# Smaller gelu and weight batches in the expert loop, with a shared list of batch edges for the scalar and vector engines

A Trainium2 kernel in raw Bass, reviewed for correctness before it was run.

## The reference

~~~python
import math
import jax, jax.numpy as jnp
from jax import lax
import numpy as np
D_MODEL = 1024
BATCH = 1
SEQ = 256
DEPTH = 2
N_A_LAYERS = DEPTH // 2
N_B_LAYERS = DEPTH - N_A_LAYERS
EPS = 1e-6
N_ADA = 6
MLSTM_HEADS = 4
MLSTM_QK_DIM = D_MODEL // (2 * MLSTM_HEADS)
MLSTM_V_DIM = D_MODEL // MLSTM_HEADS
MLSTM_CHUNK = 64
GATE_SOFTCAP = 15.0
MLSTM_QK_W = MLSTM_HEADS * MLSTM_QK_DIM
MLSTM_V_W = MLSTM_HEADS * MLSTM_V_DIM
MLSTM_PROJ = 2 * MLSTM_QK_W + MLSTM_V_W + D_MODEL + 2 * MLSTM_HEADS
FOX_HEADS = 8
FOX_HEAD_DIM = D_MODEL // FOX_HEADS
Q_BLOCK = 128
PEER_HEADS = 8
PEER_KEYS = 128
PEER_EXPERTS = PEER_KEYS * PEER_KEYS
PEER_QUERY_DIM = 256
PEER_HALF = PEER_QUERY_DIM // 2
PEER_TOPK = 16
PEER_TOKEN_CHUNK = 128
kernel_name = "yoco_mlstm_fox_peer_adaln"
F32 = jnp.float32
def _ada_rmsnorm(x, gain, shift, scale):
    xf = x.astype(F32)
    xf = xf * lax.rsqrt(jnp.mean(xf * xf, axis=-1, keepdims=True) + EPS) * gain.astype(F32)
    return (xf * (1.0 + scale[:, None, :]) + shift[:, None, :]).astype(x.dtype)
def _head_rms(t, gain):
    tf = t.astype(F32)
    tf = tf * lax.rsqrt(jnp.mean(tf * tf, axis=-1, keepdims=True) + EPS) * gain.astype(F32)
    return tf.astype(t.dtype)
def _softcap(z):
    return GATE_SOFTCAP * jnp.tanh(z / GATE_SOFTCAP)
def _mlstm_chunk_step(carry, inp):
    C, n, m = carry
    q, k, v, ig, lf = inp
    L = q.shape[2]
    causal = jnp.tril(jnp.ones((L, L), dtype=bool))
    b = jnp.cumsum(lf, axis=-1)
    d_log = jnp.where(causal, b[..., :, None] - b[..., None, :] + ig[..., None, :], -jnp.inf)
    inter = b + m[..., None]
    m_t = jnp.maximum(inter, jnp.max(d_log, axis=-1))
    w = jnp.exp(d_log - m_t[..., None])
    a_inter = jnp.exp(inter - m_t)
    s = jnp.einsum('bhtd,bhsd->bhts', q, k) * w
    num = a_inter[..., None] * jnp.einsum('bhtd,bhde->bhte', q, C) + jnp.einsum('bhts,bhse->bhte', s, v)
    den = a_inter * jnp.einsum('bhtd,bhd->bht', q, n) + jnp.sum(s, axis=-1)
    h = num / jnp.maximum(jnp.abs(den), jnp.exp(-m_t))[..., None]
    b_last = b[..., -1]
    g = b_last[..., None] - b + ig
    m_new = jnp.maximum(b_last + m, jnp.max(g, axis=-1))
    w_s = jnp.exp(g - m_new[..., None])
    decay = jnp.exp(b_last + m - m_new)
    C_new = decay[..., None, None] * C + jnp.einsum('bhs,bhsd,bhse->bhde', w_s, k, v)
    n_new = decay[..., None] * n + jnp.einsum('bhs,bhsd->bhd', w_s, k)
    return (C_new, n_new, m_new), h
def _mlstm(xn, w_in, b_i, b_f, h_gain, w_out):
    B, S, _ = xn.shape
    H, DQK, DV, L = MLSTM_HEADS, MLSTM_QK_DIM, MLSTM_V_DIM, MLSTM_CHUNK
    NC = S // L
    p = xn @ w_in
    o1 = MLSTM_QK_W
    o2 = o1 + MLSTM_QK_W
    o3 = o2 + MLSTM_V_W
    o4 = o3 + D_MODEL
    o5 = o4 + H
    q = p[..., :o1].reshape(B, S, H, DQK).astype(F32) * (DQK ** -0.5)
    k = p[..., o1:o2].reshape(B, S, H, DQK).astype(F32)
    v = p[..., o2:o3].reshape(B, S, H, DV).astype(F32)
    o_gate = jax.nn.sigmoid(p[..., o3:o4])
    ig = _softcap(p[..., o4:o5].astype(F32) + b_i.astype(F32))
    lf = jax.nn.log_sigmoid(_softcap(p[..., o5:].astype(F32) + b_f.astype(F32)))
    def to_chunks(t):
        return t.reshape(B, NC, L, H, t.shape[-1]).transpose(1, 0, 3, 2, 4)
    def gate_chunks(t):
        return t.reshape(B, NC, L, H).transpose(1, 0, 3, 2)
    init = (jnp.zeros((B, H, DQK, DV), F32), jnp.zeros((B, H, DQK), F32), jnp.zeros((B, H), F32))
    _, h = lax.scan(_mlstm_chunk_step, init,
                    (to_chunks(q), to_chunks(k), to_chunks(v), gate_chunks(ig), gate_chunks(lf)))
    h = h.transpose(1, 0, 3, 2, 4).reshape(B, S, H, DV)
    h = _head_rms(h, h_gain.reshape(H, DV)).reshape(B, S, D_MODEL).astype(xn.dtype)
    return (o_gate * h) @ w_out
def _shared_kv(x, cs, ada_w, ada_b, norm_g, w_kv, b_f, k_gain):
    B, S, _ = x.shape
    mod = cs @ ada_w.astype(F32) + ada_b.astype(F32)
    sh, sc = jnp.split(mod, 2, axis=-1)
    xn = _ada_rmsnorm(x, norm_g, sh, sc)
    p = xn @ w_kv
    k = _head_rms(p[..., :D_MODEL].reshape(B, S, FOX_HEADS, FOX_HEAD_DIM), k_gain)
    v = p[..., D_MODEL:2 * D_MODEL].reshape(B, S, FOX_HEADS, FOX_HEAD_DIM)
    log_f = jax.nn.log_sigmoid(p[..., 2 * D_MODEL:].astype(F32) + b_f.astype(F32))
    f_cum = jnp.cumsum(log_f, axis=1).transpose(0, 2, 1)
    return k.transpose(0, 2, 1, 3), v.transpose(0, 2, 1, 3), f_cum
def _fox(xn, w_qo, q_gain, w_out, k, v, f_cum):
    B, S, _ = xn.shape
    p = xn @ w_qo
    q = _head_rms(p[..., :D_MODEL].reshape(B, S, FOX_HEADS, FOX_HEAD_DIM), q_gain).transpose(0, 2, 1, 3)
    o_gate = jax.nn.sigmoid(p[..., D_MODEL:])
    scale = FOX_HEAD_DIM ** -0.5
    outs = []
    for blk in range(S // Q_BLOCK):
        lo, hi = blk * Q_BLOCK, (blk + 1) * Q_BLOCK
        logits = jnp.einsum('bhqd,bhkd->bhqk', q[:, :, lo:hi], k[:, :, :hi]).astype(F32) * scale
        logits = logits + f_cum[:, :, lo:hi, None] - f_cum[:, :, None, :hi]
        mask = jnp.arange(hi)[None, :] <= jnp.arange(lo, hi)[:, None]
        probs = jax.nn.softmax(jnp.where(mask, logits, -jnp.inf), axis=-1)
        outs.append(jnp.einsum('bhqk,bhkd->bhqd', probs.astype(v.dtype), v[:, :, :hi]))
    att = jnp.concatenate(outs, axis=2).transpose(0, 2, 1, 3).reshape(B, S, D_MODEL)
    return (o_gate * att) @ w_out
def _peer(xn, wq, subkeys, u, v):
    B, S, D = xn.shape
    tokens = xn.reshape(B * S // PEER_TOKEN_CHUNK, PEER_TOKEN_CHUNK, D)
    K = PEER_TOPK
    def chunk(xc):
        T = xc.shape[0]
        q = (xc @ wq).reshape(T, PEER_HEADS, 2, PEER_HALF)
        s = jnp.einsum('thpd,pkd->thpk', q, subkeys).astype(F32)
        s_top, i_top = lax.top_k(s, K)
        cand_s = (s_top[:, :, 0, :, None] + s_top[:, :, 1, None, :]).reshape(T, PEER_HEADS, K * K)
        cand_i = (i_top[:, :, 0, :, None] * PEER_KEYS + i_top[:, :, 1, None, :]).reshape(T, PEER_HEADS, K * K)
        best_s, pos = lax.top_k(cand_s, K)
        idx = jnp.take_along_axis(cand_i, pos, axis=-1)
        gate = jax.nn.softmax(best_s, axis=-1)
        u_sel = jnp.take(u, idx, axis=0)
        act = jax.nn.gelu(jnp.einsum('thkd,td->thk', u_sel, xc).astype(F32), approximate=False)
        v_sel = jnp.take(v, idx, axis=0)
        return jnp.einsum('thk,thkd->td', (gate * act).astype(v.dtype), v_sel)
    return lax.map(chunk, tokens).reshape(B, S, D)
def setup_inputs(seed: int = 0) -> dict:
    key = jax.random.key(seed)
    ks = jax.random.split(key, 26)
    D = D_MODEL
    s = D ** -0.5
    def nrm(k, shape, scale):
        return jax.random.normal(k, shape, F32) * scale
    def gain(k, shape):
        return 1.0 + 0.02 * jax.random.normal(k, shape, F32)
    return {
        "x": nrm(ks[0], (BATCH, SEQ, D), 1.0),
        "c": nrm(ks[1], (BATCH, D), 1.0),
        "ada_w": nrm(ks[2], (DEPTH, D, N_ADA * D), s),
        "ada_b": nrm(ks[3], (DEPTH, N_ADA * D), 0.02),
        "mix_norm": gain(ks[4], (DEPTH, D)),
        "ffn_norm": gain(ks[5], (DEPTH, D)),
        "a_w_in": nrm(ks[6], (N_A_LAYERS, D, MLSTM_PROJ), s),
        "a_b_i": nrm(ks[7], (N_A_LAYERS, MLSTM_HEADS), 0.1),
        "a_b_f": 3.0 + 3.0 * jax.random.uniform(ks[8], (N_A_LAYERS, MLSTM_HEADS), F32),
        "a_h_norm": gain(ks[9], (N_A_LAYERS, D)),
        "a_w_out": nrm(ks[10], (N_A_LAYERS, D, D), s),
        "kv_ada_w": nrm(ks[11], (D, 2 * D), s),
        "kv_ada_b": nrm(ks[12], (2 * D,), 0.02),
        "kv_norm": gain(ks[13], (D,)),
        "kv_w": nrm(ks[14], (D, 2 * D + FOX_HEADS), s),
        "kv_b_f": 2.0 + 0.5 * jax.random.normal(ks[15], (FOX_HEADS,), F32),
        "kv_k_norm": gain(ks[16], (FOX_HEAD_DIM,)),
        "b_w_qo": nrm(ks[17], (N_B_LAYERS, D, 2 * D), s),
        "b_q_norm": gain(ks[18], (N_B_LAYERS, FOX_HEAD_DIM)),
        "b_w_out": nrm(ks[19], (N_B_LAYERS, D, D), s),
        "peer_wq": nrm(ks[20], (DEPTH, D, PEER_HEADS * PEER_QUERY_DIM), s),
        "peer_subkeys": nrm(ks[21], (DEPTH, 2, PEER_KEYS, PEER_HALF), PEER_HALF ** -0.5),
        "peer_u": nrm(ks[22], (DEPTH, PEER_EXPERTS, D), s),
        "peer_v": nrm(ks[23], (DEPTH, PEER_EXPERTS, D), PEER_HEADS ** -0.5),
    }
def reference(x, c, ada_w, ada_b, mix_norm, ffn_norm, a_w_in, a_b_i, a_b_f, a_h_norm, a_w_out,
              kv_ada_w, kv_ada_b, kv_norm, kv_w, kv_b_f, kv_k_norm, b_w_qo, b_q_norm, b_w_out,
              peer_wq, peer_subkeys, peer_u, peer_v):
    cs = jax.nn.silu(c.astype(F32))
    k_sh = v_sh = f_cum = None
    for l in range(DEPTH):
        mod = cs @ ada_w[l].astype(F32) + ada_b[l].astype(F32)
        sh1, sc1, g1, sh2, sc2, g2 = jnp.split(mod, N_ADA, axis=-1)
        xn = _ada_rmsnorm(x, mix_norm[l], sh1, sc1)
        if l < N_A_LAYERS:
            y = _mlstm(xn, a_w_in[l], a_b_i[l], a_b_f[l], a_h_norm[l], a_w_out[l])
        else:
            j = l - N_A_LAYERS
            y = _fox(xn, b_w_qo[j], b_q_norm[j], b_w_out[j], k_sh, v_sh, f_cum)
        x = x + (g1[:, None, :] * y.astype(F32)).astype(x.dtype)
        xn = _ada_rmsnorm(x, ffn_norm[l], sh2, sc2)
        y = _peer(xn, peer_wq[l], peer_subkeys[l], peer_u[l], peer_v[l])
        x = x + (g2[:, None, :] * y.astype(F32)).astype(x.dtype)
        if l == N_A_LAYERS - 1:
            k_sh, v_sh, f_cum = _shared_kv(x, cs, kv_ada_w, kv_ada_b, kv_norm, kv_w, kv_b_f, kv_k_norm)
    return x
_drawn_inputs = setup_inputs
def setup_inputs(seed=0):
    import zlib
    import numpy as np
    out = dict(_drawn_inputs(seed))
    spreads = {}
    factors = {'a_b_i': 8.0,
     'a_h_norm': 3.208,
     'kv_ada_b': 4.393,
     'kv_norm': 6.573,
     'kv_k_norm': 7.718,
     'b_q_norm': 8.0}
    for name, (base, spread) in spreads.items():
        noise = np.random.default_rng([zlib.crc32(name.encode()), seed]).standard_normal(out[name].shape)
        drawn = base * np.exp(spread * noise) if base else spread * noise
        out[name] = __import__('jax').numpy.asarray(drawn.astype(out[name].dtype))
    for name, factor in factors.items():
        out[name] = (out[name] * factor).astype(out[name].dtype)
    return out
~~~

## The kernel before

This version passed the check below.

Parts that the change does not touch are left out, as marked.

~~~python
from contextlib import ExitStack
import concourse.bass as bass
from concourse import mybir
F32 = mybir.dt.float32
F32R = mybir.dt.float32r
U32 = mybir.dt.uint32
ALU = mybir.AluOpType
ACT = mybir.ActivationFunctionType
AX = mybir.AxisListType
P = 128
D = 1024
DC = D // P
T = 256
G = T // P
EPS = 1e-6
NEG = -1e30
LOWEST = -3.0e38
N_ADA = 6
ML_H = 4
ML_DK = D // (2 * ML_H)
ML_DV = D // ML_H
CAP = 15.0
FX_H = 8
FX_D = D // FX_H
PR_H = 8
PR_KEYS = 128
PR_EXPERTS = PR_KEYS * PR_KEYS
PR_K = 16
PR_ROWS = 2 * PR_H
SEL = PR_H * PR_K
WCOLS = 512
MODS = 2 * N_ADA * DC + 2 * DC
# ... lines 33 to 35 left out
KV_SH = 2 * N_ADA * DC
KV_SC = KV_SH + DC
MIX_NORM, FFN_NORM, KV_NORM, H_NORM, K_NORM, Q_NORM = 0, 2 * DC, 4 * DC, 5 * DC, 6 * DC, 6 * DC + 1
GAINS = 6 * DC + 2
# ... lines 40 to 45 left out
class Chip:
    def __init__(self, nc, ctx):
        self.nc = nc
        sb = lambda name, shape, dt=F32: ctx.enter_context(nc.sbuf_tensor(name, shape, dt))
# ... lines 50 to 57 left out
        self.pair = [ctx.enter_context(nc.psum_tensor(f"pair{k}", [P, 1024], F32)) for k in range(4)]
        self.bank = [self.pair[k // 2][:, (k % 2) * 512:(k % 2 + 1) * 512] for k in range(8)]
class Phase:
# ... lines 61 to 68 left out
    def sb(self, name, shape, dt=F32):
        return self.ctx.enter_context(self.nc.sbuf_tensor(f"{self.tag}_{name}", shape, dt))
    def sem(self, name):
        self.sems.append(self.nc.alloc_semaphore(f"{self.tag}_{name}"))
# ... lines 73 to 77 left out
VECTOR = "vector"
FEATURES = "features"
GROUP = "group"
class Project:
    def __init__(self, ph, slots, blocks, order):
        self.slots, self.blocks = slots, blocks
        self.loaded = [ph.sem(f"w_loaded{k}") for k in range(len(slots))]
        self.done = ph.sem("projected")
        self.rank = {unit: n for n, unit in enumerate(order)}
        self.last = {}
        for n, (name, _) in enumerate(order):
            self.last[name] = n + 1
        self.turn, self.before, users = {}, {}, {}
        for name, (_, _, _, slot) in blocks.items():
            self.turn[name] = len(users.setdefault(slot, []))
            self.before[name] = users[slot][-1] if users[slot] else None
            users[slot].append(name)
# ... lines 95 to 129 left out
class AdaSum:
    def __init__(self, ph, chip, mats, slots, slot_of):
        self.chip, self.mats, self.slots, self.slot_of = chip, mats, slots, slot_of
        self.loaded = [ph.sem(f"ada_loaded{n}") for n in range(len(slots))]
        self.added = ph.sem("ada_added")
        self.turn = [slot_of[:n].count(slot) for n, slot in enumerate(slot_of)]
        self.before = [max([m for m in range(n) if slot_of[m] == slot], default=None) for n, slot in enumerate(slot_of)]
    def load(self, eng, first, count):
        for n in range(first, first + count):
            m, k = divmod(n, DC)
            w, col, _ = self.mats[m]
            if self.before[n] is not None:
                eng.wait_ge(self.added, self.before[n] + 1)
            eng.dma_start(self.slots[self.slot_of[n]], w.rearrange("(p k) n -> p k n", k=DC)[:, k, col:col + D]
                          ).then_inc(self.loaded[self.slot_of[n]], 16)
    def add(self, eng, first, count):
        for n in range(first, first + count):
            m, k = divmod(n, DC)
            acc, factor, src = self.mats[m][2], self.chip.cs[:, k:k + 1], self.slots[self.slot_of[n]]
            eng.wait_ge(self.loaded[self.slot_of[n]], 16 * (self.turn[n] + 1))
            if k == 0:
                eng.tensor_scalar(acc, src, factor, None, ALU.mult).then_inc(self.added, 1)
            else:
                eng.wait_ge(self.added, n)
                eng.scalar_tensor_tensor(out=acc, in0=src, scalar=factor, in1=acc, op0=ALU.mult, op1=ALU.add
                                         ).then_inc(self.added, 1)
class Behind:
    def __init__(self, pieces, shift):
        self.pieces, self.shift = pieces, shift
        self.at = next(pieces) + shift
    def upto(self, at):
        while self.at is not None and self.at <= at:
            tile = next(self.pieces, "end")
            self.at = None if tile == "end" else at + 1 if tile is None else tile + self.shift
class GateRow:
    def __init__(self, ph, chip, diag, banks):
        self.chip, self.diag, self.banks = chip, diag, banks
        self.diag_done, self.spread, self.done = (ph.sem(n) for n in ("gate_diag_done", "gate_spread", "gate_row_done"))
    def dve(self, eng, gate):
        for c in range(DC):
            eng.tensor_scalar(self.diag[:, c * P:(c + 1) * P], self.chip.ident[:, :],
                              self.chip.mod[:, gate + c:gate + c + 1], None, ALU.mult).then_inc(self.diag_done, 1)
    def pe(self, eng, i):
        eng.wait_ge(self.diag_done, DC * (i + 1))
        for half in range(2):
            mm = eng.matmul(self.banks[half][:, :], self.chip.ones[:, :], self.diag[:, half * 512:(half + 1) * 512],
                            start=True, stop=True)
        mm.then_inc(self.spread, 1)
    def act(self, eng, i, row, pair):
        eng.wait_ge(self.spread, i + 1)
        eng.activation(row[:, :], pair[:, :], ACT.Copy).then_inc(self.done, 1)
def network(nc, chip, a, out):
    U_SLOTS = 8
    V_SLOTS = 10
    LAG = 12
    BATCH = 8
    DIAGS = 16
    LAYERS = 2
    GROUPS = LAYERS * G
    N = GROUPS * SEL
    PAIRS = PR_H // 2
    PER = 2 * PR_K
    BLOCKS = GROUPS * PAIRS
    NEAR_AT = 32
    ACT_SHIFT, DVE_SHIFT, POOL_SHIFT = 5, 14, 14 + U_SLOTS
    u_rows = a["peer_u"].rearrange("l e d -> (l e) d")
    v_rows = a["peer_v"].rearrange("l e d -> (l e) d")
    wi, wk, wq = a["a_w_in"][0], a["kv_w"], a["b_w_qo"][0]
    qk_cols, v_cols = ML_H * ML_DK, ML_H * ML_DV
    GATES = 2 * qk_cols + v_cols + D
    with ExitStack() as ctx:
        ph = Phase(nc, ctx, "net")
        bank, pair, x = chip.bank, chip.pair, chip.x
        acc = (pair[0], pair[1])
        work = ph.sb("work", [P, 6 * D])
        A, B, C, Dw, E, F = (work[:, n * D:(n + 1) * D] for n in range(6))
        u_all, v_all = ph.sb("u", [P, U_SLOTS * D]), ph.sb("v", [P, V_SLOTS * D])
        ub = [u_all[:, n * D:(n + 1) * D] for n in range(U_SLOTS)]
        vb = [v_all[:, n * D:(n + 1) * D] for n in range(V_SLOTS)]
        kT = ph.sb("kT", [P, FX_H, T])
        v = ph.sb("values", [P, G, D])
        sc0 = ph.sb("sc", [P, 2 * D])
        spare = ph.sb("spare", [P, 4 * T])
        x_tok = ph.sb("x_tok", [P, D])
        cols = ph.sb("cols", [P, 4 * N])
        row_ffn, row_mix = ph.sb("row_ffn", [P, D]), ph.sb("row_mix", [P, D])
        diags = ph.sb("diags", [P, DIAGS * P])
        diag = [diags[:, k * P:(k + 1) * P] for k in range(DIAGS)]
        flat = kT[:, :, :].rearrange("p h t -> p (h t)")
        weight_slots = [part.rearrange("p (c n) -> p c n", c=DC) for part in (
            u_all[:, 0:4 * D], v_all[:, 0:4 * D], v_all[:, 4 * D:8 * D], ph.sb("w0", [P, 4 * D])[:, :],
            ph.sb("w1", [P, 4 * D])[:, :])]
        blocks = {"k": (wi, qk_cols, FEATURES, 0), "q": (wi, 0, FEATURES, 1),
                  "v0": (wi, 2 * qk_cols, GROUP, 2), "v1": (wi, 2 * qk_cols + WCOLS, GROUP, 3),
                  "o0": (wi, 2 * qk_cols + v_cols, GROUP, 4), "o1": (wi, 2 * qk_cols + v_cols + WCOLS, GROUP, 0),
                  "out0": (a["a_w_out"][0], 0, GROUP, 1), "out1": (a["a_w_out"][0], WCOLS, GROUP, 2)}
        wide = [f"wq{n}" for n in range(4)] + [f"vec{n}" for n in range(8)]
        for n in range(4):
            blocks[f"wq{n}"] = (a["peer_wq"][0], n * WCOLS, GROUP, 3 + n % 2)
        for n in range(8):
            blocks[f"vec{n}"] = (a["ada_w"][1], G1 * D + n * WCOLS, VECTOR, 3 + n % 2)
        CHAIN = ("K0", "K1", "Q0", "Q1", "V0", "V1", "O0", "O1", "OUT0", "OUT1", "WQ0", "WQ1", "WQ2", "WQ3")
        source = [(wk, 0), (wk, 1), (wq, 0), (wq, 1), (wk, 2), (wk, 3), (wq, 2), (wq, 3), (a["b_w_out"][0], 0),
                  (a["b_w_out"][0], 1)] + [(a["peer_wq"][1], n) for n in range(4)]
        for g in range(G):
            for n, name in enumerate(CHAIN):
                blocks[f"{name}/{g}"] = (source[n][0], source[n][1] * WCOLS, GROUP, 3 + n % 2)
        FIRST = [(0, 0), (0, 1), (1, 0), (1, 1), (0, 2), (0, 3), (1, 2), (1, 3)]
# ... lines 238 to 242 left out
        VECTORS = 8
        so = [v_all[:, (8 + g) * D:(9 + g) * D] for g in range(G)]
        ada_slots = [src[:, n * D:(n + 1) * D] for src in (u_all, v_all) for n in range(8)] + so
        ada = AdaSum(ph, chip, [(a["ada_w"][0], 0, sc0[:, 0:D]), (a["ada_w"][0], D, sc0[:, D:2 * D]),
                                (a["ada_w"][0], 2 * D, cols[:, 0:D]), (a["ada_w"][0], 3 * D, cols[:, D:2 * D]),
                                (a["ada_w"][0], 4 * D, sc0[:, 0:D]), (a["ada_w"][0], 5 * D, sc0[:, D:2 * D]),
                                (a["ada_w"][1], D, row_ffn[:, :]), (a["ada_w"][1], 0, B[:, :]),
# ... lines 250 to 252 left out
        ADA = 80
# ... lines 254 to 262 left out
        xT = work[:, 2 * D:4 * D].rearrange("p (g c t) -> p g c t", g=G, c=DC)
        dot, act, w = (cols[:, n * N:(n + 1) * N] for n in range(3))
        idx = cols[:, 3 * N:4 * N].rearrange("p (i k) -> p i k", i=BLOCKS).bitcast(U32)
        row = flat[0:1, 0:2 * WCOLS]
        sc = [part.rearrange("p (r k) -> p r k", k=PR_KEYS) for part in (sc0[:, :], v[:, :, :].rearrange("p g d -> p (g d)"))]
# ... lines 268 to 284 left out
        posf = ph.sb("posf", [P, 2, 2, PR_K])
        key = ph.sb("key", [P, 2, PER])
        gate = ph.sb("gate", [P, BLOCKS, 2, PR_K])
        gsum = ph.sb("gsum", [P, 2])
        wf = ph.sb("wf", [P, DC, FX_H])
# ... lines 290 to 320 left out
        v_in = [ph.sem(f"v_in{k}") for k in range(V_SLOTS)]
        copied, tok_turned, dot_done, gelu_done, w_done, diag_done, summed = (
            ph.sem(n) for n in ("x_copied", "tok_turned", "dot_done", "gelu_done", "w_done", "weight_diag_done",
                                "summed"))
        row_done, vec_ps = ph.sem("row_done"), ph.sem("vec_ps")
# ... lines 326 to 340 left out
        NORM = {(0, 0, 1): 0, (0, 1, 1): 1, (0, 0, 2): 2, (0, 1, 2): 3,
                (1, 0, 1): 4, (1, 0, 2): 5, (1, 1, 1): 6, (1, 1, 2): 7}
        RANK = {(0, g, j): r for r, (g, j) in enumerate(FIRST)}
        RANK.update({(1, g, j): 8 + 4 * g + j for g in range(G) for j in range(4)})
        QUERY_AT = {2: 1, 3: 3, 4: 6, 5: 12, 6: 18, 7: 24}
        ROW_AT, VEC_AT, VEC_EVERY = 34, 40, 9
        VEC_END = VEC_AT + VEC_EVERY * (VECTORS - 1) + 3
        START = [SEL * (g + 1) for g in range(G)]
        BATCHES = [2, 4]
        WIDTH = [P, 2 * P]
        before = [0, BATCHES[0]]
        END = [39, 46]
        WQ_EVERY = 3
        AUX = bank[7]
# ... lines 355 to 388 left out
        def _(eng):
# ... lines 390 to 435 left out
            def gather(rows, n, slot, landed):
                i, k = divmod(n, PER)
                eng.indirect_dma_start(slot, None, rows,
                                       bass.IndirectOffsetOnAxis(ap=idx[:, i, k:k + 1], axis=0)).then_inc(landed, 16)
# ... lines 440 to 442 left out
            for n in range(N + LAG):
                if n < N:
                    if n % PER == 0:
                        eng.wait_ge(idx_done, n // PER + 1)
                    if n >= U_SLOTS:
                        eng.wait_ge(dot_done, n - U_SLOTS + 1)
                    behind.upto(n)
                    gather(u_rows, n, ub[n % U_SLOTS], u_in[n % U_SLOTS])
# ... lines 451 to 459 left out
        def _(eng):
            def turn(dst, src):
                for c in range(DC):
                    mm = eng.transpose(dst[:, c * P:(c + 1) * P], src[:, c * P:(c + 1) * P], chip.ident[:, :])
                return mm
            def column_sums(src, first, count, to):
                for j in range(count):
                    mm = eng.matmul(to[:, j:j + 1], src[:, (first + j) * P:(first + j + 1) * P], chip.ones[:, 0:1],
                                    start=True, stop=True)
                mm.then_inc(ada_ps, 1)
# ... lines 470 to 501 left out
            eng.wait_ge(mod_ready, 1)
            for n, src in enumerate((ai, em)):
                for g in range(G):
                    at = 96 + (n * G + g) * ML_H
# ... lines 506 to 544 left out
            for half in range(2):
                eng.matmul(pair[1][:, half * 512:(half + 1) * 512], chip.ones[:, :], cols[:, half * 512:(half + 1) * 512],
                           start=True, stop=False)
                mm = eng.matmul(pair[1][:, half * 512:(half + 1) * 512], chip.ones[0:1, :],
                                gate_bias[:, half * 512:(half + 1) * 512], start=False, stop=True)
            mm.then_inc(row_ps, 1)
            eng.wait_ge(cols_done, 2)
            column_sums(cols, DC, DC, AUX[:, 2 * DC:3 * DC])
            pj.whole(eng, "o0", 0, bank[1], C)
            eng.wait_ge(ml_evac, 8)
# ... lines 555 to 575 left out
            def query(r, name, src, half):
                if r >= 2 and half == 0:
                    eng.wait_ge(q_copied, r - 1)
                pj.part(eng, name, FIRST[r][0] if r < 8 else 0, bank[6 + r % 2], src, half)
# ... lines 580 to 677 left out
            def chain(g):
# ... lines 679 to 723 left out
                def score(b):
                    row_bank, sc_b = batch_banks(b)
                    n = before[g] + b
                    if b >= 2:
                        eng.wait_ge(y_done, n - 1)
                    for i, h in enumerate(batch_heads(g, b)):
                        at = slice(i * width, (i + 1) * width)
                        eng.matmul(row_bank[:, at], chip.ident[0:FX_H, h:h + 1].to_broadcast([FX_H, P]), Fr[:, 0:width],
                                   start=True, stop=True)
# ... lines 733 to 743 left out
                def attend(b):
                    n = before[g] + b
                    eng.wait_ge(pT_done, n + 1)
                    y_ps, half = batch_banks(b)[1], (b % 2) * 512
                    for i, h in enumerate(batch_heads(g, b)):
                        for j in range(width // P):
                            mm = eng.matmul(y_ps[:, i * P:(i + 1) * P],
# ... lines 751 to 823 left out
            for n in range(N):
                q, k = divmod(n, SEL)
                eng.wait_ge(v_in[n % V_SLOTS], 16 * (n // V_SLOTS + 1))
                eng.wait_ge(diag_done, n + 1)
                if k == 0 and q >= 2:
                    eng.wait_ge(x_ffn, q - 1)
                for half in range(2):
                    at = slice(half * 512, (half + 1) * 512)
                    mm = eng.matmul(acc[q % 2][:, at], diag[n % DIAGS][:, :], vb[n % V_SLOTS][:, at],
                                    start=(k == 0), stop=(k == SEL - 1))
# ... lines 834 to 836 left out
        def _(eng):
# ... lines 838 to 856 left out
            def scale(i, g):
                eng.wait_ge(root_done, i + 1)
                eng.activation((A, B)[g if i < 4 else 0], x[:, g, :], ACT.Copy, scale=ss[:, i:i + 1]).then_inc(xs_done, 1)
            def evacuate(dst, src, coef, shift, first, count):
                for c in range(first, first + count):
                    done = eng.activation(dst[:, c * P:(c + 1) * P], src[:, c * P:(c + 1) * P], ACT.Identity,
                                          scale=coef[:, c:c + 1], bias=chip.mod[:, shift + c:shift + c + 1])
                return done
            def exponent(i):
                eng.wait_ge(diff_done, i + 1)
                eng.activation(gate[:, i, :, :], gate[:, i, :, :], ACT.Exp).then_inc(exp_done, 1)
            for g in range(G):
                eng.wait_ge(x_in[g], 16)
# ... lines 870 to 959 left out
            def copy_tokens(layer, g):
                eng.wait_ge(tok_turned, layer * (G + 1) + g + 1)
                if layer:
                    eng.wait_ge(dot_done, SEL * (g + 1) + NEAR_AT)
                    eng.wait_ge(tok_near, g + 2)
                eng.activation(x_tok[:, :], pair[2][:, :], ACT.Copy).then_inc(copied, 1)
            def copy_half(half, copied):
                eng.wait_ge(tok_turned, 2 + half)
                eng.wait_ge(dot_done, NEAR_AT)
                eng.wait_ge(tok_near, 1)
                eng.activation(x_tok[:, half * 512:(half + 1) * 512], AUX[:, :], ACT.Copy).then_inc(copied, 1)
# ... lines 971 to 979 left out
            copy_scores(1, sc[0], 1)
            exponent(0)
            def near_tokens(q):
                eng.wait_ge(copied, q + 1)
# ... lines 984 to 1008 left out
            def vectors():
                yield ROW_AT + 6
                eng.wait_ge(ada_ps, 9)
                rows.act(eng, 0, row_ffn, pair[2])
                for u in range(VECTORS):
                    yield VEC_AT + VEC_EVERY * u + 1
# ... lines 1015 to 1019 left out
                yield VEC_END + 6
                rows.act(eng, 1, row_mix, pair[2])
            def chain(g):
                s, e = START[g], START[g] + END[g]
                width = WIDTH[g]
                first, second = NORM[1, g, 1], NORM[1, g, 2]
                yield s + 2
                eng.wait_ge(x_ffn, g + 1)
                square(first, g)
                near_tokens(g + 1)
                yield s + 5
                scale(first, g)
                yield s + 7
                eng.wait_ge(x_turned, first + 1)
                for half in (1, 0):
                    if half == 0:
# ... lines 1036 to 1064 left out
                def soft(b):
                    n, half = before[g] + b, (b % 2) * 512
                    eng.wait_ge(max_done, n + 1)
                    if b >= 2:
                        eng.wait_ge(pT_ps, n - 1)
                    for i, h in enumerate(batch_heads(g, b)):
                        at = slice(half + i * width, half + (i + 1) * width)
                        done = eng.activation(B[:, at], A[:, at], ACT.Exp, bias=nmax[:, h:h + 1],
                                              accum_out=rsum[:, h:h + 1])
# ... lines 1074 to 1098 left out
                    take(3)
                yield e + 1
                eng.wait_ge(y_turned, g + 1)
                eng.activation(B, pair[2][:, :], ACT.Copy).then_inc(yT_done, 1)
                yield e + 7
                eng.wait_ge(x_mix, G + g + 1)
                square(second, g)
                yield e + 10
                scale(second, g)
                yield e + 12
                eng.wait_ge(x_turned, second + 1)
                evacuate(C, pair[2], coef_ffn[1], mod_col(1, SH2), DC // 2, DC // 2).then_inc(xn_done, 1)
                yield e + 14
                copy_tokens(1, g)
                for j in range(5):
                    r, at = 8 + 4 * g + j, e + 13 + WQ_EVERY * j
                    if j >= 1:
                        yield at + 1
                        copy_turned(r - 1)
                    if j < 4:
                        yield at + 2
                        copy_query(r, f"WQ{j}/{g}", 0)
                    if j >= 1:
                        yield at + 3
                        eng.wait_ge(idx_done, 4 + 8 * g)
                        copy_scores(r - 1, sc[0], j - 1)
                if g == 1:
                    yield e + 14 + 5 * WQ_EVERY
                    rows.act(eng, 2, row_ffn, pair[2])
            def everything():
                yield from first_queries()
                yield from vectors()
                yield from chain(0)
                yield from chain(1)
                yield START[1] + SEL + 2
                eng.wait_ge(x_ffn, G + 1)
                near_tokens(3)
            behind = Behind(everything(), ACT_SHIFT)
            EACH = PER // BATCH
            for b in range(N // BATCH):
                at = slice(b * BATCH, (b + 1) * BATCH)
                eng.wait_ge(dot_done, BATCH * (b + 1))
                eng.activation(act[:, at], dot[:, at], ACT.Gelu).then_inc(gelu_done, 1)
                if b % EACH == EACH // 2 and b // EACH + 1 < BLOCKS:
                    exponent(b // EACH + 1)
                eng.wait_ge(w_done, b + 1)
                for n in range(b * BATCH, (b + 1) * BATCH):
                    if n >= DIAGS:
                        eng.wait_ge(summed, n - DIAGS + 1)
                    eng.activation(diag[n % DIAGS][:, :], chip.ident[:, :], ACT.Copy, scale=w[:, n:n + 1]
                                   ).then_inc(diag_done, 1)
                    behind.upto(n)
        @block.vector
        def _(eng):
            n_step = Count()
            def step(instruction):
                instruction.then_inc(dve_step, 1)
                return n_step.up()
            def top16(rows):
                upper = [step(eng.max(out[..., 0:8], values)) for values, out, _, _ in rows]
                yield
                taken_out = []
                for r, (values, out, index, spare) in enumerate(rows):
                    eng.wait_ge(dve_step, upper[r])
                    eng.max_index(index[..., 0:8], out[..., 0:8], values)
                    taken_out.append(step(eng.match_replace(spare, out[..., 0:8], values, LOWEST)))
                    if r % 2:
                        yield
                lower = []
                for r, (_, out, _, spare) in enumerate(rows):
                    eng.wait_ge(dve_step, taken_out[r])
                    lower.append(step(eng.max(out[..., 8:16], spare)))
                yield
                for r, (_, out, index, spare) in enumerate(rows):
                    eng.wait_ge(dve_step, lower[r])
                    step(eng.max_index(index[..., 8:16], out[..., 8:16], spare))
                    if r % 2:
                        yield
            def route(i):
                q, b = divmod(i, PAIRS)
                scores = sc[1 if q == 1 else 0]
                eng.wait_ge(sc_done, RANK[q // G, q % G, b] + 1)
                yield from top16([(scores[:, 4 * b + r, :], top[:, r, :], topi[:, r, :], left[:, r, :])
                                  for r in range(4)])
                eng.wait_ge(dve_step, n_step.n)
# ... lines 1184 to 1191 left out
                eng.wait_ge(dve_step, n_step.n)
                eng.tensor_tensor(gate[:, i, :, :], best[:, :, :], best[:, :, 0:1].to_broadcast([P, 2, PR_K]),
                                  ALU.subtract).then_inc(diff_done, 1)
                step(eng.tensor_scalar(posk[:, 0, :, :], pos[:, :, :], 4, None, ALU.logical_shift_right))
                step(eng.tensor_scalar(posk[:, 1, :, :], pos[:, :, :], 15, None, ALU.bitwise_and))
                eng.wait_ge(dve_step, n_step.n)
                step(eng.tensor_copy(posf[:, :, :, :], posk[:, :, :, :]))
                yield
                eng.wait_ge(dve_step, n_step.n)
                wide = [P, 2, PR_K, PR_K]
                equal, masked = [], []
                for half in range(2):
                    equal.append(step(eng.tensor_tensor(eq[:, half, :, :, :], posf[:, half, :, :].unsqueeze(3).to_broadcast(wide),
                                           chip.iota[:, 0:PR_K].unsqueeze(1).unsqueeze(1).to_broadcast(wide),
                                           ALU.is_equal)))
                    yield
                for half in range(2):
                    keys = topf[:, :, :].rearrange("p (h two) k -> p h two k", two=2)[:, :, half, :]
                    eng.wait_ge(dve_step, equal[half])
                    masked.append(step(eng.tensor_tensor(eq[:, half, :, :, :], eq[:, half, :, :, :],
                                                         keys.unsqueeze(2).to_broadcast(wide), ALU.mult)))
                    yield
                for half in range(2):
                    eng.wait_ge(dve_step, masked[half])
                    step(eng.tensor_reduce(key[:, half, :].rearrange("p (h k) -> p h k", h=2),
                                           eq[:, half, :, :, :], AX.X, ALU.add))
                    yield
                eng.wait_ge(dve_step, n_step.n)
                eng.wait_ge(dve_step, step(eng.scalar_tensor_tensor(
                    out=key[:, 0, :], in0=key[:, 0, :], scalar=float(PR_KEYS), in1=key[:, 1, :],
                    op0=ALU.mult, op1=ALU.add)))
                eng.tensor_scalar(idx[:, i, :], key[:, 0, :], float(q // G * PR_EXPERTS), None, ALU.add
                                  ).then_inc(idx_done, 1)
            def normalise(i):
                eng.wait_ge(exp_done, i + 1)
                eng.wait_ge(dve_step, step(eng.tensor_reduce(gsum[:, :], gate[:, i, :, :], AX.X, ALU.add)))
                eng.wait_ge(dve_step, step(eng.reciprocal(gsum[:, :], gsum[:, :])))
                eng.wait_ge(dve_step, step(eng.tensor_tensor(
                    gate[:, i, :, :], gate[:, i, :, :], gsum[:, :].unsqueeze(2).to_broadcast([P, 2, PR_K]), ALU.mult)))
            def weigh(b):
                cols = slice(b * BATCH, (b + 1) * BATCH)
                i, k = divmod(b * BATCH, PER)
                eng.wait_ge(gelu_done, b + 1)
                eng.tensor_tensor(w[:, cols], act[:, cols],
                                  gate[:, i, :, :].rearrange("p h k -> p (h k)")[:, k:k + BATCH], ALU.mult
                                  ).then_inc(w_done, 1)
            READY = {8: START[0] + END[0] + 20, 12: START[1] + END[1] + 20}
            READY.update({i: QUERY_AT[RANK[0, i // PAIRS, i % PAIRS]] + 7 for i in range(2, 2 * PAIRS)})
            def routes():
                yield 1 - DVE_SHIFT
                for i in range(1, BLOCKS):
                    if i in READY:
                        yield READY[i]
                    yield from route(i)
            def mean(i):
                eng.wait_ge(ss_done, i + 1)
                eng.tensor_scalar(ss[:, i:i + 1], ss[:, i:i + 1], 1.0 / D, EPS, ALU.mult, ALU.add).then_inc(mean_done, 1)
            def evacuate(dst, src, coef, shift, first, count):
                for c in range(first, first + count):
                    done = eng.tensor_scalar(dst[:, c * P:(c + 1) * P], src[:, c * P:(c + 1) * P], coef[:, c:c + 1],
                                             chip.mod[:, shift + c:shift + c + 1], ALU.mult, ALU.add)
                return done
            def coefficients(dst, scale, gain):
                return eng.scalar_tensor_tensor(out=dst[:, :], in0=chip.mod[:, scale:scale + DC], scalar=1.0,
                                                in1=chip.gains[:, gain:gain + DC], op0=ALU.add, op1=ALU.mult)
            def add_mod(at, src, count):
                return step(eng.tensor_tensor(chip.mod[:, at:at + count], chip.mod[:, at:at + count], src, ALU.add))
            def add_mix(g, y):
                tmp = (A, B)[g]
                eng.wait_ge(dve_step, step(eng.tensor_tensor(tmp, y[:, :], row_mix[:, :], ALU.mult)))
                eng.tensor_tensor(x[:, g, :], x[:, g, :], tmp, ALU.add).then_inc(x_mix, 1)
            def add_ffn(q):
                g = q % G
                if q:
                    eng.wait_ge(x_ffn, q)
                eng.wait_ge(summed, SEL * (q + 1))
                eng.wait_ge(rows.done, 2 if q < G else 3)
                eng.wait_ge(dve_step, step(eng.tensor_tensor(A, acc[g][:, :], row_ffn[:, :], ALU.mult)))
                eng.tensor_tensor(x[:, g, :], x[:, g, :], A, ALU.add).then_inc(x_ffn, 1)
            def mlstm_scale(g):
                eng.wait_ge(num_sq, g + 1)
                d, e, r = den[:, g, :], ecol[:, g, :], rr[:, g, :]
                eng.wait_ge(dve_step, step(eng.tensor_copy(r, AUX[:, 112 + g * ML_H:112 + (g + 1) * ML_H])))
# ... lines 1275 to 1281 left out
            def mlstm_y(g, src):
# ... lines 1283 to 1286 left out
                for h in range(ML_H):
                    at = slice(h * ML_DV, (h + 1) * ML_DV)
                    done = eng.scalar_tensor_tensor(out=dst[:, at], in0=src[:, at], scalar=rr[:, g, h:h + 1],
                                                    in1=so[g][:, at], op0=ALU.mult, op1=ALU.mult)
# ... lines 1291 to 1364 left out
            mlstm_scale(1)
            for n, _ in enumerate(route(0)):
                if n == 9:
                    mlstm_y(1, pair[0])
# ... lines 1369 to 1395 left out
            def chain(g):
                s, e = START[g], START[g] + END[g]
                heads, width = FX_H // BATCHES[g], WIDTH[g]
                first, second = NORM[1, g, 1], NORM[1, g, 2]
                yield s + 1
                add_ffn(g)
                yield s + 3
                mean(first)
                yield s + 7
                eng.wait_ge(x_turned, first + 1)
                for half in (0, 1):
                    if half == 1:
# ... lines 1408 to 1415 left out
                eng.wait_ge(f_abs, 3 * g + 3)
                here = slice(g * P, (g + 1) * P)
                eng.wait_ge(dve_step, step(eng.tensor_tensor(lf[:, :], mn[:, :], az[:, :], ALU.subtract)))
                ones = chip.ones[0:FX_H, 0:1].to_broadcast([FX_H, P])
# ... lines 1420 to 1451 left out
                def logits(b):
# ... lines 1453 to 1456 left out
                    if b >= 2:
                        eng.wait_ge(pr_done, n - 1)
                    for i, h in enumerate(batch_heads(g, b)):
                        at = slice(half + i * width, half + (i + 1) * width)
                        last = step(eng.scalar_tensor_tensor(out=A[:, at], in0=row_bank[:, i * width:(i + 1) * width],
                                                             scalar=Fcol[:, h:h + 1], in1=mask[:, T - width:T],
# ... lines 1463 to 1471 left out
                def gate_out(b):
# ... lines 1473 to 1476 left out
                    eng.wait_ge(dve_step, step(eng.reciprocal(rsum[:, at:at + heads], rsum[:, at:at + heads])))
                    for i, h in enumerate(batch_heads(g, b)):
                        cut = slice(h * P, (h + 1) * P)
                        done = eng.scalar_tensor_tensor(out=Dw[:, cut], in0=batch_banks(b)[1][:, i * P:(i + 1) * P],
                                                        scalar=rsum[:, h:h + 1], in1=F[:, cut],
# ... lines 1482 to 1493 left out
                gate_out(1)
                if g == 1:
                    yield s + 39
                    gate_out(2)
                    logits(3)
                    yield s + 44
                    gate_out(3)
                yield e + 6
                eng.wait_ge(pj.done, pj.through(f"OUT1/{g}"))
                eng.wait_ge(dve_step, step(eng.tensor_tensor(A, pair[3][:, :], row_mix[:, :], ALU.mult)))
                eng.tensor_tensor(x[:, g, :], x[:, g, :], A, ALU.add).then_inc(x_mix, 1)
                yield e + 8
                mean(second)
                yield e + 12
                eng.wait_ge(x_turned, second + 1)
                evacuate(C, pair[2], coef_ffn[1], mod_col(1, SH2), 0, DC // 2).then_inc(xn_done, 1)
                if g == 1:
                    yield e + 12 + 5 * WQ_EVERY
                    rows.dve(eng, mod_col(1, G2))
            def everything():
                yield from vectors()
                yield from chain(0)
                yield from chain(1)
                yield START[1] + SEL + 1
                add_ffn(2)
            ahead = Behind(routes(), DVE_SHIFT)
            behind = Behind(everything(), DVE_SHIFT)
            for n in range(N):
                q, k = divmod(n, SEL)
                if k == 0:
                    eng.wait_ge(copied, q + 1)
                eng.wait_ge(u_in[n % U_SLOTS], 16 * (n // U_SLOTS + 1))
                u = ub[n % U_SLOTS]
                if k == NEAR_AT:
                    eng.wait_ge(tok_near, q + 1)
                tokens = x_tok if k < NEAR_AT else acc[(q + 1) % 2]
                eng.scalar_tensor_tensor(out=u, in0=u, scalar=1.0, in1=tokens[:, :], op0=ALU.mult,
                                         op1=ALU.mult, accum_out=dot[:, n:n + 1]).then_inc(dot_done, 1)
                if n == BATCH:
                    normalise(0)
                if n >= BATCH and n % BATCH == 2:
                    weigh(n // BATCH - 1)
                ahead.upto(n)
                if n % PER == PER - 2 and n // PER + 1 < BLOCKS:
                    normalise(n // PER + 1)
                behind.upto(n)
            weigh(N // BATCH - 1)
            add_ffn(3)
def program(nc, a, out):
    with ExitStack() as ctx:
        network(nc, Chip(nc, ctx), a, out)
_INS = ["x", "c", "ada_w", "ada_b", "mix_norm", "ffn_norm", "a_w_in", "a_b_i", "a_b_f", "a_h_norm", "a_w_out",
        "kv_ada_w", "kv_ada_b", "kv_norm", "kv_w", "kv_b_f", "kv_k_norm", "b_w_qo", "b_q_norm", "b_w_out",
        "peer_wq", "peer_subkeys", "peer_u", "peer_v"]
def kernel(**inputs):
    import numpy as np
    import concourse.bacc as bacc
    from concourse.bass_utils import run_bass_kernel_spmd
    nc = bacc.Bacc("TRN2", target_bir_lowering=False, num_devices=1)
    arrays, args = {}, {}
    for name in _INS:
        v = np.ascontiguousarray(inputs[name])
        if name == "x":
            v = v.reshape(T, D)
        arrays[f"in_{name}"] = v
        args[name] = nc.dram_tensor(f"in_{name}", v.shape, mybir.dt.from_np(v.dtype), kind="ExternalInput").ap()
    out = nc.dram_tensor("out_x", (T, D), F32, kind="ExternalOutput").ap()
    program(nc, args, out)
    r = run_bass_kernel_spmd(nc, [arrays], core_ids=[0])
    return r.results[0]["out_x"].reshape(1, T, D)
~~~

## The change

The expert loop handled the 512 selected experts per token lane in batches of eight: gelu on the scalar engine, the gate multiply on the vector engine, then one diagonal matrix per expert. The change halves the batch to four after the first block of 32, so that a finished dot product reaches its diagonal and matmul sooner. The first block keeps batches of eight. Both engines take their boundaries from one list, `EDGES`, so the gelu, weigh and diagonal steps keep matching counts.

~~~diff
--- before.py
+++ after.py
@@ -181,16 +181,17 @@
 def network(nc, chip, a, out):
     U_SLOTS = 8
     V_SLOTS = 10
     LAG = 12
-    BATCH = 8
+    BATCH = 4
     DIAGS = 16
     LAYERS = 2
     GROUPS = LAYERS * G
     N = GROUPS * SEL
     PAIRS = PR_H // 2
     PER = 2 * PR_K
     BLOCKS = GROUPS * PAIRS
+    EDGES = list(range(0, PER, 2 * BATCH)) + list(range(PER, N + 1, BATCH))
     NEAR_AT = 32
     ACT_SHIFT, DVE_SHIFT, POOL_SHIFT = 5, 14, 14 + U_SLOTS
     u_rows = a["peer_u"].rearrange("l e d -> (l e) d")
     v_rows = a["peer_v"].rearrange("l e d -> (l e) d")
@@ -1133,17 +1134,15 @@
                 yield START[1] + SEL + 2
                 eng.wait_ge(x_ffn, G + 1)
                 near_tokens(3)
             behind = Behind(everything(), ACT_SHIFT)
-            EACH = PER // BATCH
-            for b in range(N // BATCH):
-                at = slice(b * BATCH, (b + 1) * BATCH)
-                eng.wait_ge(dot_done, BATCH * (b + 1))
-                eng.activation(act[:, at], dot[:, at], ACT.Gelu).then_inc(gelu_done, 1)
-                if b % EACH == EACH // 2 and b // EACH + 1 < BLOCKS:
-                    exponent(b // EACH + 1)
+            for b, (first, end) in enumerate(zip(EDGES, EDGES[1:])):
+                eng.wait_ge(dot_done, end)
+                eng.activation(act[:, first:end], dot[:, first:end], ACT.Gelu).then_inc(gelu_done, 1)
+                if first % PER == PER // 2 and first // PER + 1 < BLOCKS:
+                    exponent(first // PER + 1)
                 eng.wait_ge(w_done, b + 1)
-                for n in range(b * BATCH, (b + 1) * BATCH):
+                for n in range(first, end):
                     if n >= DIAGS:
                         eng.wait_ge(summed, n - DIAGS + 1)
                     eng.activation(diag[n % DIAGS][:, :], chip.ident[:, :], ACT.Copy, scale=w[:, n:n + 1]
                                    ).then_inc(diag_done, 1)
@@ -1228,13 +1227,14 @@
                 eng.wait_ge(dve_step, step(eng.reciprocal(gsum[:, :], gsum[:, :])))
                 eng.wait_ge(dve_step, step(eng.tensor_tensor(
                     gate[:, i, :, :], gate[:, i, :, :], gsum[:, :].unsqueeze(2).to_broadcast([P, 2, PR_K]), ALU.mult)))
             def weigh(b):
-                cols = slice(b * BATCH, (b + 1) * BATCH)
-                i, k = divmod(b * BATCH, PER)
+                first, end = EDGES[b], EDGES[b + 1]
+                cols = slice(first, end)
+                i, k = divmod(first, PER)
                 eng.wait_ge(gelu_done, b + 1)
                 eng.tensor_tensor(w[:, cols], act[:, cols],
-                                  gate[:, i, :, :].rearrange("p h k -> p (h k)")[:, k:k + BATCH], ALU.mult
+                                  gate[:, i, :, :].rearrange("p h k -> p (h k)")[:, k:k + end - first], ALU.mult
                                   ).then_inc(w_done, 1)
             READY = {8: START[0] + END[0] + 20, 12: START[1] + END[1] + 20}
             READY.update({i: QUERY_AT[RANK[0, i // PAIRS, i % PAIRS]] + 7 for i in range(2, 2 * PAIRS)})
             def routes():
@@ -1528,17 +1528,17 @@
                     eng.wait_ge(tok_near, q + 1)
                 tokens = x_tok if k < NEAR_AT else acc[(q + 1) % 2]
                 eng.scalar_tensor_tensor(out=u, in0=u, scalar=1.0, in1=tokens[:, :], op0=ALU.mult,
                                          op1=ALU.mult, accum_out=dot[:, n:n + 1]).then_inc(dot_done, 1)
-                if n == BATCH:
+                if n == 2 * BATCH:
                     normalise(0)
-                if n >= BATCH and n % BATCH == 2:
-                    weigh(n // BATCH - 1)
+                if n - 2 in EDGES[1:-1]:
+                    weigh(EDGES.index(n - 2) - 1)
                 ahead.upto(n)
                 if n % PER == PER - 2 and n // PER + 1 < BLOCKS:
                     normalise(n // PER + 1)
                 behind.upto(n)
-            weigh(N // BATCH - 1)
+            weigh(len(EDGES) - 2)
             add_ffn(3)
 def program(nc, a, out):
     with ExitStack() as ctx:
         network(nc, Chip(nc, ctx), a, out)
~~~

## The check

The check is the build for the chip, then a run in the instruction-level simulator with its race detector on. The run must end, and the outputs must be finite and agree with the reference within bounds. The ways it can end:

A. it passes
B. a data race: two accesses to the same memory (SBUF, PSUM or DRAM) that nothing orders, a PSUM bank conflict among them
C. a semaphore race: a wait that different increments can meet, or an increment or clear that is not ordered with a wait and can change what the wait sees
D. deadlock or hang: instructions wait on each other for ever, whether the build finds the cycle, the simulator stops, or the run times out
E. NaN or inf turns up in an output or on the way
F. wrong values: finite, but they differ from the reference by more than the check allows
G. a read of memory that was never written or still holds another tile's data, or an access out of bounds
H. the build refuses the kernel: no space, an operand or instruction that the hardware rules do not allow, or a check of the builder such as low-precision accumulation
I. the chip stops the program with an error

## The review, before the run

**Batch bookkeeping.** `EDGES` is 0, 8, 16, 24, 32, 36, …, 512, which is 125 entries and 124 batches.
- The scalar engine increments `gelu_done` 124 times.
- On the vector engine, `n - 2 in EDGES[1:-1]` fires `weigh` 123 times, for batches 0 to 122. `weigh(len(EDGES) - 2)` adds batch 123.
- The waits on `gelu_done` and `w_done` for `b + 1` match these counts.

**Shapes and coverage.** No batch crosses a multiple of 32, so `k:k + end - first` stays inside one block's 32 gates. Every column of `act` and `w` is written once before it is read. Safe.

**Gates.** `normalise(0)` still runs at n = 8, before `weigh(0)` at n = 10. `normalise(i+1)` runs at n = 32i+30, and that block's first weigh comes at 32(i+1)+6 or later. Safe.

**`exponent`.** `first % PER == PER // 2` holds once per block, at first = 16, 48, 80, and so on. Routes run one piece per step and well ahead. Route 2 starts at n = 27 and route 8 at n = 201, while their exponents are due around n = 52 and n = 244. Safe.

**Diagonals.** The ring of 16 is still guarded by `summed >= n - DIAGS + 1`. No new memory sharing appears, so a race is unlikely. Arithmetic and operand rules are unchanged.

**The interleaved side work deserves the least trust.** `Behind` injects other work into each engine's stream at fixed offsets. The offsets remain `ACT_SHIFT, DVE_SHIFT = 5, 14`. Each engine has one in-order stream, so a blocked injected wait also blocks the next gelu. Batch size therefore sets how far the vector engine can run while the scalar engine waits inside a piece.

Suppose the scalar engine stops in a piece at the last diagonal of a batch ending at e.
- Its next gelu covers [e, e+BATCH), and `weigh` needs that gelu at n = e+BATCH+2.
- With eight, the vector engine finishes n = e+9 before it stalls.
- With four, it finishes only n = e+5.

Now take `chain(0)`, with `START[0]` = 128.
- Scalar: `yield s + 2` gives tile 130, so the piece runs after diagonal 130+5 = 135. Its first instruction is `eng.wait_ge(x_ffn, g + 1)`, which needs `x_ffn >= 1`.
- Vector: `yield s + 1` gives tile 129, so `add_ffn(0)`, the source of that increment, runs in `behind.upto(143)`.

Diagonal 135 is the last of batch [132, 136). The scalar engine therefore waits for `x_ffn` before it issues the gelu for [136, 140). At n = 142 the vector engine has 142 − 2 = 140 in `EDGES` and calls `weigh` for [136, 140). That call waits for the missing gelu. `add_ffn(0)` is due one step later, at n = 143, and cannot be reached.

The cycle is: scalar waits `x_ffn`; the vector engine must pass `weigh` at n = 142; `weigh` waits `gelu_done`; the scalar engine must pass `x_ffn`.

No earlier trigger rescues it. The previous scalar tile is `VEC_END + 6` = 112, so the chain piece lands exactly at 135. In `Behind.upto`, `self.at` is 143 on the vector side, so n = 142 does not release it. No other increment of `x_ffn` is shown; the first comes from `add_ffn(0)`.

In the old version, diagonal 135 ended batch [128, 136). The next weigh came at n = 146, after `add_ffn(0)` at 143, so it ran. `chain(1)` has the same alignment: 258+5 = 263 ends [260, 264), the blocking weigh is at 270, and `add_ffn(1)` is due at 271.

Other injected waits in the omitted parts can lose slack too and could stop even earlier, also as a hang.

Chances: A 4%, B 1%, C 1%, D 91%, E 0.5%, F 1%, G 0.5%, H 0.5%, I 0.5%.

Forecast: D

## The result

The version deadlocked.

~~~text
DeadlockException: Deadlock detected!
simulate(): machine quiescent with 11 timeline(s) still parked — deadlock:
  core 0 I-101: parked on SemWait { wait: SyncWait { sync_type: semaphore, id: 105, ant_name: Some("net_projected"), wait_mode: sem_ge_imm, wait_value: Some(33), wait_reg: None }, receive_overhead_ns: 0 }
  core 0 I-11104: parked on SemWait { wait: SyncWait { sync_type: semaphore, id: 205, ant_name: Some("net_gelu_done"), wait_mode: sem_ge_imm, wait_value: Some(31), wait_reg: None }, receive_overhead_ns: 7 }
  core 0 I-11106: parked on DeviceAcquire { device: Engine { engine: DVE, component: WAIT_STAGE }, role: OTHER, parts: DeviceParts { mask: 65535, mode: 0 } }
  core 0 I-11108: parked on DeviceAcquire { device: Engine { engine: DVE, component: WAIT_STAGE }, role: OTHER, parts: DeviceParts { mask: 65535, mode: 0 } }
  core 0 I-1483: parked on SemWait { wait: SyncWait { sync_type: semaphore, id: 204, ant_name: Some("net_dot_done"), wait_mode: sem_ge_imm, wait_value: Some(144), wait_reg: None }, receive_overhead_ns: 8 }
  core 0 I-5736: parked on SemWait { wait: SyncWait { sync_type: semaphore, id: 216, ant_name: Some("net_xs_done"), wait_mode: sem_ge_imm, wait_value: Some(5), wait_reg: None }, receive_overhead_ns: 12 }
  core 0 I-8464: parked on DeviceAcquire { device: Engine { engine: Activation, component: WAIT_STAGE }, role: OTHER, parts: DeviceParts { mask: 65535, mode: 0 } }
  core 0 I-8464: parked on SemWait { wait: SyncWait { sync_type: semaphore, id: 211, ant_name: Some("net_x_ffn"), wait_mode: sem_ge_imm, wait_value: Some(1), wait_reg: None }, receive_overhead_ns: 8 }
  core 0 I-8466: parked on DeviceAcquire { device: Engine { engine: Activation, component: WAIT_STAGE }, role: OTHER, parts: DeviceParts { mask: 65535, mode: 0 } }
  core 0 I-8468: parked on DeviceAcquire { device: Engine { engine: Activation, component: WAIT_STAGE }, role: OTHER, parts: DeviceParts { mask: 65535, mode: 0 } }
  core 0 I-8470: parked on DeviceAcquire { device: Engine { engine: Activation, component: WAIT_STAGE }, role: OTHER, parts: DeviceParts { mask: 65535, mode: 0 } }
  Core 0: ACT waits for DVE, DVE waits for ACT.
  Core 0: ACT is stuck at I-8464 (Activation, kernel.py:856): net_x_ffn (Sem211) is 0 and must be >= 1. DVE I-11111 (TensorTensor, kernel.py:1270) would add 1, but comes 4 instructions after I-11104, where DVE is stuck; 3 more instructions would add to it.
[cut]
~~~

## The repair

A later version passed the same check. Against the failing version:

~~~diff
--- before.py
+++ after.py
@@ -186,19 +186,19 @@
     DIAGS = 16
     LAYERS = 2
     GROUPS = LAYERS * G
     N = GROUPS * SEL
     PAIRS = PR_H // 2
     PER = 2 * PR_K
     BLOCKS = GROUPS * PAIRS
     EDGES = list(range(0, PER, 2 * BATCH)) + list(range(PER, N + 1, BATCH))
     NEAR_AT = 32
-    ACT_SHIFT, DVE_SHIFT, POOL_SHIFT = 5, 14, 14 + U_SLOTS
+    ACT_SHIFT, DVE_SHIFT, POOL_SHIFT = 8, 14, 14 + U_SLOTS
     u_rows = a["peer_u"].rearrange("l e d -> (l e) d")
     v_rows = a["peer_v"].rearrange("l e d -> (l e) d")
     wi, wk, wq = a["a_w_in"][0], a["kv_w"], a["b_w_qo"][0]
     qk_cols, v_cols = ML_H * ML_DK, ML_H * ML_DV
     GATES = 2 * qk_cols + v_cols + D
     with ExitStack() as ctx:
         ph = Phase(nc, ctx, "net")
         bank, pair, x = chip.bank, chip.pair, chip.x
         acc = (pair[0], pair[1])
~~~

## Why

**The fault.** `BATCH = 4` shortens how far the vector engine can run while the scalar engine is held inside a piece. The offsets `ACT_SHIFT, DVE_SHIFT, POOL_SHIFT = 5, 14, 14 + U_SLOTS` stayed as they were for batches of eight.

**Scalar engine, in code order.** `chain(0)` has s = 128. `yield s + 2` gives tile 130, and 130 + 5 = 135, so the piece runs in `behind.upto(n)` after diagonal 135. Its first line is `eng.wait_ge(x_ffn, g + 1)`, with value 1. Diagonal 135 closes the batch [132, 136). The gelu for [136, 140) therefore stands after this wait.

**Vector engine, in code order.** For b of 4 or more, `EDGES[b]` is 16 + 4b, so batch 30 is [136, 140). At n = 142, `n - 2` is 140, which is entry 31, and `weigh(30)` runs. It waits `eng.wait_ge(gelu_done, b + 1)`, that is 31. `add_ffn(0)` comes from `yield s + 1`: 129 + 14 = 143. It stands one trip after that weigh.

**The cycle.** The scalar engine waits for `x_ffn`, whose increment stands behind `weigh(30)` on the vector engine. The vector engine waits for `gelu_done` to reach 31, and that increment stands behind the `x_ffn` wait on the scalar engine.

The tool's lines agree. I-11104 waits for `net_gelu_done` 31 and I-8464 waits for `net_x_ffn` 1. The message names I-11111, "4 instructions after I-11104", as the next increment of `x_ffn`. The wait for `net_dot_done` 144 fits the gather of n = 151 (151 − 8 + 1), because the vector engine had finished its dot product for n = 142. The waits on `net_xs_done` and `net_projected` look like consequences: `xs_done` 5 comes from `scale(4, ...)`, which follows on the blocked scalar stream.

**The rule.** If a scalar piece blocks in a batch ending at e, the releasing vector piece must come before the weigh of the next batch. That weigh is at e + 10 with batches of eight and e + 6 with four. Within one trip, `weigh` comes before `behind.upto(n)`. Before the change e was 136 and the weigh was at 146, after 143. After the change it is at 142.

Four later printed places would have met a cycle of the same kind (not run):
- `chain(1)` waits after diagonal 263. The weigh is at 270 and `add_ffn(1)` at 271.
- The last piece of `everything()` waits after diagonal 391. The weigh is at 398 and `add_ffn(2)` at 399.
- `chain(0)` waits for `x_mix` at `yield e + 7`, after diagonal 174 + 5 = 179. The weigh is at 186, and the vector piece at `yield e + 6` that adds to `x_mix` is at 173 + 14 = 187.
- `chain(1)` waits for `x_mix` after diagonal 309 + 5 = 314. The weigh is at 322, and the vector piece is at 308 + 14 = 322, after the weigh in the same trip.

**The repair.** Its only changed value is `ACT_SHIFT`, from 5 to 8. The three `x_ffn` waits move to diagonals 138, 266 and 394. Diagonal 138 lies in [136, 140), whose gelu has already been issued, so `weigh(30)` passes. The next weigh is at 146, after `add_ffn(0)` at 143. The other two get weighs at 274 and 402, after 271 and 399. The two `x_mix` waits move to diagonals 182 and 317, with weighs at 190 and 326, after 187 and 322. `EDGES`, `weigh` and the diagonal loop are unchanged and were not at fault.

This is a cure and not a silenced check: the order of the instructions changes and the cycle is gone. It is still a tuned offset, since nothing in the code shown ties the shift to the batch size.

**Not settled.** By the same arithmetic a shift of 7 or 9 would also free these five places (not run). A shift of 6 would not: the `x_mix` wait of `chain(1)` would stand after diagonal 315, the last of [312, 316), and the weigh would still be at 322, ahead of its release. Whether 7 or 9 suits the pieces in the omitted lines, and why 8 was chosen, is not shown.

## On a chip

A chip would hang as well, though no chip run is shown. The Trainium skill's page on PSUM says the scalar and vector engine queues are strict FIFO, so neither engine can step past its blocked wait. The page "Debugging Trainium Hangs" lists an unsatisfiable set of semaphore waits as a cause of kernel hangs.

## The review in hindsight

The forecast was right, and the run stopped at the place the review named. The deciding step was to turn both `yield` values into loop trips, 130 + 5 = 135 and 129 + 14 = 143, and to set them against the trip at which `weigh` for [136, 140) runs, n = 142. Balanced totals of `gelu_done` and `w_done` did not end the search; the review went on to the order of the waits within each stream. The comparison with the old batch, where the weigh came at 146, shows why the earlier version passed.

One real gap is small. The review named `chain(1)` as a second case and sent the rest to "the omitted parts". Three more cases are printed: the two `x_mix` waits of the scalar `chain`, after diagonals 179 and 314, with blocking weighs at 186 and 322 and releases at 187 and later in trip 322, and the last piece of `everything()` on the scalar engine, at 386 + 5 = 391, against `add_ffn(2)` at 385 + 14 = 399, with the blocking weigh at 398. This does not affect the forecast, because the first case stops the run.

## What to carry to other kernels

When side work is injected into in-order engine streams at fixed offsets, a batch size is also a limit on how far one engine can run while another waits. After a change of batch size, recompute for each injected wait the trip where it blocks, the trip where its release is issued, and the first trip at which the releasing engine needs the blocked one. Matching totals of increments and waits do not show that the order is free of cycles.
